# A change to a kernel

A Trainium2 kernel in Tile for eight cores. Each change is traced through the code before it is run; then its result is given, and at the end why.

## The inputs

From the reference program:

~~~python
D_MODEL = 1024
BATCH = 1
SEQ = 256
DEPTH = 2
N_A_LAYERS = DEPTH // 2
N_B_LAYERS = DEPTH - N_A_LAYERS
GDN_HEADS = 8
GDN_HEAD_DIM = D_MODEL // GDN_HEADS
GDN_WIDTH = GDN_HEADS * GDN_HEAD_DIM
CONV_K = 4
GDN_CHUNK = 64
A_IN_COLS = 4 * GDN_WIDTH + 2 * GDN_HEADS
MOBA_HEADS = 8
MOBA_HEAD_DIM = D_MODEL // MOBA_HEADS
MOBA_WIDTH = MOBA_HEADS * MOBA_HEAD_DIM
MOBA_BLOCK = 256
MOBA_TOP_K = 3
MOBA_Q_CHUNK = 32
DEEPNORM_ALPHA = (2 * DEPTH) ** 0.25
DEEPNORM_BETA = (8 * DEPTH) ** -0.25
LN_EPS = 1e-5
RMS_EPS = 1e-6
kernel_name = "yoco_gated_deltanet_moba_deepnorm"
_drawn_inputs = setup_float32
def setup_float32(seed: int = 0) -> dict:
    key = jax.random.key(0)
    ks = jax.random.split(key, 16)
    nrm = jax.random.normal
    f32 = jnp.float32
    x = nrm(ks[0], (BATCH, SEQ, D_MODEL), f32)
    a_w_in = nrm(ks[1], (N_A_LAYERS, D_MODEL, A_IN_COLS), f32) * D_MODEL ** -0.5
    a_conv_w = nrm(ks[2], (N_A_LAYERS, CONV_K, 3 * GDN_WIDTH), f32) * CONV_K ** -0.5
    a_A_log = jnp.log(jax.random.uniform(ks[3], (N_A_LAYERS, GDN_HEADS), f32, 1.0, 16.0))
    dt = jnp.exp(jax.random.uniform(ks[4], (N_A_LAYERS, GDN_HEADS), f32,
                                    math.log(1e-3), math.log(1e-1)))
    a_dt_bias = jnp.log(jnp.expm1(dt))
    a_norm_w = 1.0 + 0.02 * nrm(ks[5], (N_A_LAYERS, GDN_HEAD_DIM), f32)
    a_w_out = nrm(ks[6], (N_A_LAYERS, GDN_WIDTH, D_MODEL), f32) * GDN_WIDTH ** -0.5 * DEEPNORM_BETA
    a_ln_g = 1.0 + 0.02 * nrm(ks[7], (N_A_LAYERS, D_MODEL), f32)
    a_ln_b = 0.02 * nrm(ks[8], (N_A_LAYERS, D_MODEL), f32)
    b_w_kv = nrm(ks[9], (D_MODEL, 2 * MOBA_WIDTH), f32) * D_MODEL ** -0.5
    b_w_in = nrm(ks[10], (N_B_LAYERS, D_MODEL, 2 * MOBA_WIDTH), f32) * D_MODEL ** -0.5
    b_w_out = nrm(ks[11], (N_B_LAYERS, MOBA_WIDTH, D_MODEL), f32) * MOBA_WIDTH ** -0.5 * DEEPNORM_BETA
    b_ln_g = 1.0 + 0.02 * nrm(ks[12], (N_B_LAYERS, D_MODEL), f32)
    b_ln_b = 0.02 * nrm(ks[13], (N_B_LAYERS, D_MODEL), f32)
    return {"x": x, "a_w_in": a_w_in, "a_conv_w": a_conv_w, "a_A_log": a_A_log,
            "a_dt_bias": a_dt_bias, "a_norm_w": a_norm_w, "a_w_out": a_w_out,
            "a_ln_g": a_ln_g, "a_ln_b": a_ln_b, "b_w_kv": b_w_kv, "b_w_in": b_w_in,
            "b_w_out": b_w_out, "b_ln_g": b_ln_g, "b_ln_b": b_ln_b}
def setup_float32(seed=0):
    import zlib
    import numpy as np
    out = dict(_drawn_inputs(seed))
    spreads = {}
    factors = {'a_norm_w': 8.0, 'a_ln_g': 2.864, 'a_ln_b': 2.924, 'b_ln_g': 2.884, 'b_ln_b': 2.747}
    for name, (base, spread) in spreads.items():
        noise = np.random.default_rng([zlib.crc32(name.encode()), seed]).standard_normal(out[name].shape)
        drawn = base * np.exp(spread * noise) if base else spread * noise
        out[name] = __import__('jax').numpy.asarray(drawn.astype(out[name].dtype))
    for name, factor in factors.items():
        out[name] = (out[name] * factor).astype(out[name].dtype)
    return out
def setup_inputs():
    return {k: jnp.asarray(v).astype(jnp.bfloat16) for k, v in setup_float32(0).items()}
~~~

## The kernel

This version passes the check below.

~~~python
import numpy as np
import ml_dtypes
from concourse import mybir
import concourse.bass as bass
BF = mybir.dt.bfloat16
F32 = mybir.dt.float32
ACT = mybir.ActivationFunctionType
OP = mybir.AluOpType
AX = mybir.AxisListType
ET = mybir.EngineType
GROUPS = [list(range(8))]
ALPHA = float((2 * 2) ** 0.25)
SC = float(128 ** -0.5)
def input_shard_spec():
    return {}
def _consts():
    i = np.arange(128)
    I, J = i[:, None], i[None, :]
    low = I > J
    m2 = -1.0 * (low & (I // 2 == J // 2))
    m8 = -1.0 * (low & (I // 8 == J // 8) & (I // 2 != J // 2))
    m32 = -1.0 * (low & (I // 32 == J // 32) & (I // 8 != J // 8))
    m128 = -1.0 * (low & (I // 32 != J // 32))
    up = 1.0 * (J >= I)
    cneg = -1e30 * (J > I)
    b16 = np.concatenate([m2, m8, m32, m128, up, cneg], axis=1).astype(ml_dtypes.bfloat16)
    blk = ((1.0 / 1024) * (I % 32 == J % 32)).astype(np.float32)
    return b16, blk
def kernel(tc, ins, outs):
    nc = tc.nc
    out = outs[0]
    b16_np, blk_np = _consts()
    cb_d = nc.inline_tensor(b16_np, name="cb16")
    blk_d = nc.inline_tensor(blk_np, name="cblk")
    from contextlib import ExitStack
    with ExitStack() as st:
        sb = st.enter_context(tc.sbuf_pool(name="sb", bufs=1))
        ps = st.enter_context(tc.psum_pool(name="ps", bufs=1))
        st.enter_context(tc.manual_schedule(engines={ET.PE, ET.Activation, ET.DVE, ET.Pool, ET.SP}))
        def T(shape, dt, name):
            return sb.tile(shape, dt, name=name)
        def B(k, shape, name, dt=F32):
            return ps.tile(shape, dt, name=name, tag=f"b{k}", bufs=1)
        V, S, G, P, Y = nc.vector, nc.scalar, nc.gpsimd, nc.tensor, nc.sync
        x_sb = T([128, 4, 2, 256], BF, "x_sb")
        xv = ins["x"][0].rearrange("(a p) (q c) -> p q a c", p=128, c=256)
        Y.dma_start(out=x_sb[:, 0], in_=xv[:, 0])
        S.dma_start(out=x_sb[:, 1], in_=xv[:, 1])
        Y.dma_start(out=x_sb[:, 2], in_=xv[:, 2])
        S.dma_start(out=x_sb[:, 3], in_=xv[:, 3])
        dum = T([128, 512], BF, "dum")
        V.memset(dum[:], 0.0)
        pid = Y.partition_id()
        pidv = V.partition_id()
        WA = T([128, 4, 8, 128], BF, "WA")
        wav = ins["a_w_in"][0].rearrange("(a p) c -> p a c", p=128)
        a_off = [1024, 2048, 0, 3072]
        wab = T([128, 8, 16], BF, "wab")
        S.dma_start(out=wab[:], in_=ins["a_w_in"][0, :, 4096:4112].rearrange("(a p) c -> p a c", p=128))
        al = T([128, 2, 8], BF, "al")
        cwr = T([4, 3, 128], BF, "cwr")
        cwv = ins["a_conv_w"][0].rearrange("j (s r) -> j s r", s=3)
        for h in range(2):
            Y.dma_start(out=WA[:, 0, 4 * h:4 * h + 4], in_=wav[:, 4 * h:4 * h + 4, bass.ds(pid * 128 + a_off[0], 128)])
        Y.dma_start(out=cwr[:], in_=cwv[:, :, bass.ds(pid * 128, 128)])
        cb = T([128, 6, 128], BF, "cb")
        Y.dma_start(out=cb[:], in_=cb_d[:, :].rearrange("p (a c) -> p a c", c=128))
        M2, M8, M32, M128, UP, CNEG = (cb[:, k, :] for k in range(6))
        for s in (1, 2, 3):
            Y.dma_start(out=WA[:, s], in_=wav[:, :, bass.ds(pid * 128 + a_off[s], 128)])
        BLKt = T([128, 128], F32, "BLKt")
        Y.dma_start(out=BLKt[:], in_=blk_d[:, :])
        BLK = BLKt[:]
        nwr = T([1, 128], BF, "nwr")
        Y.dma_start(out=nwr[:], in_=ins["a_norm_w"][0:1, :])
        xres = T([128, 256], BF, "xres")
        Y.dma_start(out=xres[:], in_=ins["x"][0, bass.ds(pid * 32, 32), :].rearrange("t (j f) -> j t f", f=256))
        rows = T([128, 4, 256], BF, "rows")
        def load_rows(r, nm):
            Y.dma_start(out=rows[:, r, :], in_=ins[nm][0:1, :].rearrange("o (j f) -> j o f", f=256).to_broadcast([4, 32, 256]))
        WO1 = T([128, 8, 1024], BF, "WO1")
        wo1v = ins["a_w_out"][0].rearrange("(a p) c -> p a c", p=128)
        for a in range(4):
            Y.dma_start(out=WO1[:, 2 * a:2 * a + 2], in_=wo1v[:, 2 * a:2 * a + 2])
        WB = T([128, 4, 8, 128], BF, "WB")
        kvv = ins["b_w_kv"].rearrange("(a p) c -> p a c", p=128)
        qzv = ins["b_w_in"][0].rearrange("(a p) c -> p a c", p=128)
        Y.dma_start(out=WB[:, 0], in_=kvv[:, :, bass.ds(pid * 128, 128)])
        Y.dma_start(out=WB[:, 1], in_=qzv[:, :, bass.ds(pid * 128, 128)])
        Y.dma_start(out=WB[:, 2], in_=qzv[:, :, bass.ds(pid * 128 + 1024, 128)])
        Y.dma_start(out=WB[:, 3], in_=kvv[:, :, bass.ds(pid * 128 + 1024, 128)])
        load_rows(0, "a_ln_g")
        load_rows(1, "a_ln_b")
        WO2 = T([128, 8, 1024], BF, "WO2")
        wo2v = ins["b_w_out"][0].rearrange("(a p) c -> p a c", p=128)
        IDN = T([128, 128], BF, "IDN")
        G.memset(IDN[:], 0.0)
        G.affine_select(out=IDN[:], in_=IDN[:], compare_op=OP.not_equal, fill=1.0, base=0, pattern=[[-1, 128]], channel_multiplier=1)
        G.dma_start(out=al[:, 0, :], in_=ins["a_A_log"][0:1, :].partition_broadcast(128))
        G.dma_start(out=al[:, 1, :], in_=ins["a_dt_bias"][0:1, :].partition_broadcast(128))
        TRI = T([128, 128], F32, "TRI")
        G.memset(TRI[:], 1.0)
        G.affine_select(out=TRI[:], in_=TRI[:], compare_op=OP.is_ge, fill=0.0, base=0, pattern=[[1, 128]], channel_multiplier=-1)
        cst = T([128, 8], F32, "cst")
        V.memset(cst[:, 0:1], float(np.e))
        V.memset(cst[:, 1:2], 4e-6)
        V.memset(cst[:, 2:3], 0.0)
        V.memset(cst[:, 4:6], -0.5)
        V.memset(cst[:, 6:8], 0.5)
        ep = T([1, 2], F32, "ep")
        V.memset(ep[:, 0:1], 0.0)
        V.memset(ep[:, 1:2], 1e-5 / (ALPHA * ALPHA))
        onef = T([128, 128], F32, "onef")
        V.memset(onef[:], 1.0)
        ones = T([128, 1], BF, "ones")
        V.memset(ones[:], 1.0)
        onesq = T([128, 128], BF, "onesq")
        V.memset(onesq[:], 1.0)
        pre = T([128, 3, 260], BF, "pre")
        V.memset(pre[:, :, 0:4], 0.0)
        scr = T([128, 1], F32, "scr")
        S.activation(scr[:], cst[:, 2:3], ACT.Softplus)
        nw = [0]
        def warm(n, bk, cols=512):
            nw[0] += 1
            w = B(bk, [128, 512], f"wm{nw[0]}")
            for _ in range(n):
                P.matmul(w[:, 0:cols], dum[:, 0:128], dum[:, 0:cols], start=True, stop=True)
        def mm(o, *pairs):
            for n, (a, b) in enumerate(pairs):
                P.matmul(o, a[:], b[:], start=(n == 0), stop=(n == len(pairs) - 1))
        warm(4, 7)
        xT = T([128, 8, 256], BF, "xT")
        for q in range(4):
            if q < 3:
                pt = B(q, [128, 2, 256], f"pt{q}", BF)
                pts = [pt[:, 0, :], pt[:, 1, :]]
            else:
                pts = [B(3 + c, [128, 256], f"pt3{c}", BF)[:] for c in range(2)]
            for c in range(2):
                for t in range(2):
                    P.transpose(pts[c][:, 128 * t:128 * t + 128], x_sb[:, q, t, 128 * c:128 * c + 128], IDN[:])
            if q < 3:
                V.tensor_copy(xT[:, 2 * q:2 * q + 2, :], pt[:])
            else:
                V.tensor_copy(xT[:, 6, :], pts[0])
                S.copy(xT[:, 7, :], pts[1])
        pg = B(0, [128, 2, 16], "pg")
        for t in range(2):
            for k in range(8):
                P.matmul(pg[:, t, :], xT[:, k, 128 * t:128 * t + 128], wab[:, k, :], start=(k == 0), stop=(k == 7))
        pss = B(5, [128, 2], "pss")
        P.matmul(pss[:, 0:2], onef[0:1, :], cst[0:1, 1:2].to_broadcast([1, 2]), start=True, stop=False)
        pcw = B(1, [128, 3, 4], "pcw", BF)
        ppk = B(2, [128, 256], "ppk")
        for k in range(4):
            P.matmul(ppk[:], WA[:, 0, k, :], xT[:, k, :], start=(k == 0), stop=False)
        for s in range(3):
            P.transpose(pcw[:, s, :], cwr[:, s, :], IDN[0:4, 0:4])
        for k in range(4, 8):
            P.matmul(ppk[:], WA[:, 0, k, :], xT[:, k, :], start=False, stop=(k == 7))
        alf = T([128, 2], F32, "alf")
        V.tensor_copy(alf[:], al[:, :, bass.ds(pidv, 1)].rearrange("p a o -> p (a o)"))
        ea = T([128, 1], F32, "ea")
        G.tensor_tensor(ea[:], cst[:, 0:1], alf[:, 0:1], OP.pow)
        ga = T([128, 2], F32, "ga")
        V.tensor_scalar(ga[:], pg[:, :, bass.ds(pidv + 8, 1)].rearrange("p a o -> p (a o)"), alf[:, 1:2], None, OP.add)
        gb = T([128, 2], F32, "gb")
        V.tensor_copy(gb[:], pg[:, :, bass.ds(pidv, 1)].rearrange("p a o -> p (a o)"))
        sp = T([128, 2], F32, "sp")
        S.activation(sp[:], ga[:], ACT.Softplus)
        tb = T([128, 2], F32, "tb")
        S.activation(tb[:], gb[:], ACT.Tanh, scale=0.5)
        gg = T([128, 2], F32, "gg")
        cw = T([128, 12], F32, "cw")
        cwb = T([128, 12], BF, "cwb")
        V.tensor_copy(cw[:], pcw[:].rearrange("p s j -> p (s j)"))
        V.tensor_copy(cwb[:], pcw[:].rearrange("p s j -> p (s j)"))
        diag = T([128, 3, 4, 128], BF, "diag")
        def mkdiag(s, j0, j1):
            G.tensor_tensor(diag[:, s, j0:j1, :], IDN[:].unsqueeze(1).to_broadcast([128, j1 - j0, 128]),
                            cwb[:, 4 * s + j0:4 * s + j1].unsqueeze(2).to_broadcast([128, j1 - j0, 128]), OP.mult)
        V.tensor_scalar(gg[:], sp[:], ea[:], -1.0, OP.mult, OP.mult)
        V.tensor_scalar(diag[:, 1, 0, :], IDN[:], cw[:, 4:5], None, OP.mult)
        V.tensor_scalar(diag[:, 1, 1, :], IDN[:], cw[:, 5:6], None, OP.mult)
        mkdiag(1, 2, 4)
        V.tensor_copy(pre[:, 0, 4:260], ppk[:])
        mkdiag(2, 0, 4)
        mkdiag(0, 0, 4)
        gbc = [gg[:, t:t + 1].to_broadcast([128, 128]) for t in range(2)]
        pgr = [B(7, [128, 128], "pgr0"), B(3, [128, 128], "pgr1")]
        pgc = B(6, [128, 2], "pgc")
        P.matmul(pgc[:, 0:1], TRI[:], gg[:, 0:1], start=True, stop=True)
        P.matmul(pgc[:, 1:2], onef[:], gg[:, 0:1], start=True, stop=False)
        P.matmul(pgc[:, 1:2], TRI[:], gg[:, 1:2], start=False, stop=True)
        pck = B(2, [128, 256], "pck")
        for j in range(4):
            P.matmul(pck[:], diag[:, 1, j, :], pre[:, 0, 1 + j:257 + j], start=(j == 0), stop=(j == 3))
        P.matmul(pgr[0][:], gbc[0], TRI[:], start=True, stop=True)
        P.matmul(pgr[1][:], gbc[0], onef[:], start=True, stop=False)
        P.matmul(pgr[1][:], gbc[1], TRI[:], start=False, stop=True)
        gcc = T([128, 2], F32, "gcc")
        ngc = T([128, 2], F32, "ngc")
        V.tensor_scalar_mul(ngc[:], pgc[:], -1.0)
        V.tensor_copy(gcc[:], pgc[:])
        beta = T([128, 2], F32, "beta")
        V.tensor_scalar(beta[:], tb[:], 0.5, 0.5, OP.mult, OP.add)
        dl = T([128, 2, 128], F32, "dl")
        E = T([128, 2, 128], BF, "E")
        BD10 = T([128, 128], BF, "BD10")
        DT = T([128, 3, 128], BF, "DT")
        thk = T([128, 256], F32, "thk")
        S.activation(thk[:], pck[:], ACT.Tanh, scale=0.5)
        S.activation(dl[:, 0, :], pgr[0][:], ACT.Abs, bias=ngc[:, 0:1])
        S.activation(E[:, 0, :], dl[:, 0, :], ACT.Exp, scale=-1.0)
        S.activation(dl[:, 1, :], pgr[1][:], ACT.Abs, bias=ngc[:, 1:2])
        S.activation(E[:, 1, :], dl[:, 1, :], ACT.Exp, scale=-1.0)
        S.activation(BD10[:], pgr[0][:], ACT.Exp, scale=-1.0, bias=gcc[:, 1:2])
        S.activation(DT[:, 2, :], pgr[1][:], ACT.Exp, bias=ngc[:, 0:1])
        sT = T([128, 2, 256], BF, "sT")
        kT, qT = sT[:, 0, :], sT[:, 1, :]
        EM = T([128, 2, 128], BF, "EM")
        Eb = T([128, 2, 128], BF, "Eb")
        k2 = T([128, 256], BF, "k2")
        V.scalar_tensor_tensor(kT, thk[:], 1.0, pck[:], OP.add, OP.mult)
        V.tensor_tensor(k2[:], kT, kT, OP.mult)
        V.scalar_tensor_tensor(EM[:, 0, :], E[:, 0, :], beta[:, 0:1], M2, OP.mult, OP.mult)
        for t in (1, 0):
            G.tensor_scalar(Eb[:, t, :], E[:, t, :], beta[:, t:t + 1], None, OP.mult)
        pG = [B(4, [128, 2, 128], "pG0"), B(6, [128, 128], "pG1")]
        ppv = B(0, [128, 256], "ppv")
        def mmv(k0, k1):
            for k in range(k0, k1):
                P.matmul(ppv[:], WA[:, 1, k, :], xT[:, k, :], start=(k == 0), stop=(k == 7))
        mmv(0, 2)
        kt = [kT[:, 0:128], kT[:, 128:256]]
        mm(pG[0][:, 0, :], (kt[0], kt[0]))
        mm(pG[1][:], (kt[1], kt[1]))
        mm(pG[0][:, 1, :], (kt[1], kt[0]))
        for t in range(2):
            P.matmul(pss[:, t:t + 1], k2[:, 128 * t:128 * t + 128], ones[:], start=False, stop=(t == 1))
        mmv(2, 8)
        ppq = B(1, [128, 256], "ppq")
        def mmq(k0, k1):
            for k in range(k0, k1):
                P.matmul(ppq[:], WA[:, 2, k, :], xT[:, k, :], start=(k == 0), stop=(k == 7))
        mmq(0, 4)
        rc = T([128, 2], F32, "rc")
        V.reciprocal(rc[:], pss[:])
        V.scalar_tensor_tensor(EM[:, 1, :], E[:, 0, :], beta[:, 0:1], M8, OP.mult, OP.mult)
        C2 = [T([128, 128], BF, f"C2_{t}") for t in range(2)]
        C2t = [T([128, 128], BF, f"C2t_{t}") for t in range(2)]
        C8 = [T([128, 128], BF, f"C8_{t}") for t in range(2)]
        Ak = T([128, 2, 128], BF, "Ak")
        S.activation(Ak[:, 1, :], pG[1][:], ACT.Copy, scale=rc[:, 1:2])
        V.scalar_tensor_tensor(C2[0][:], pG[0][:, 0, :], rc[:, 0:1], EM[:, 0, :], OP.mult, OP.mult)
        V.scalar_tensor_tensor(C8[0][:], pG[0][:, 0, :], rc[:, 0:1], EM[:, 1, :], OP.mult, OP.mult)
        V.transpose(C2t[0][:], C2[0][:])
        V.tensor_tensor(Ak[:, 1, :], Ak[:, 1, :], Eb[:, 1, :], OP.mult)
        V.tensor_tensor(C2[1][:], Ak[:, 1, :], M2, OP.mult)
        V.tensor_tensor(C8[1][:], Ak[:, 1, :], M8, OP.mult)
        V.transpose(C2t[1][:], C2[1][:])
        S.copy(pre[:, 1, 4:260], ppv[:])
        X, Xt = [0, 0], [0, 0]
        for t in range(2):
            X[t], Xt[t] = T([128, 128], BF, f"X2_{t}"), T([128, 128], BF, f"X2t_{t}")
        for t in range(2):
            G.tensor_tensor(X[t][:], C2[t][:], IDN[:], OP.add)
            G.tensor_tensor(Xt[t][:], C2t[t][:], IDN[:], OP.add)
        Cm = T([128, 2, 2, 128], BF, "Cm")
        C10 = T([128, 128], BF, "C10")
        nb1 = T([128, 1], F32, "nb1")
        H = {}
        def f_ak():
            S.activation(Ak[:, 0, :], pG[0][:, 0, :], ACT.Copy, scale=rc[:, 0:1])
            G.tensor_tensor(Ak[:, 0, :], Ak[:, 0, :], Eb[:, 0, :], OP.mult)
            G.tensor_tensor(Cm[:, 0], Ak[:], M32.unsqueeze(1).to_broadcast([128, 2, 128]), OP.mult)
            G.tensor_tensor(rk[:], rc[:], cst[:, 6:8], OP.pow)
            G.tensor_tensor(bvk[:], rk[:], beta[:], OP.mult)
            G.tensor_tensor(Cm[:, 1], Ak[:], M128.unsqueeze(1).to_broadcast([128, 2, 128]), OP.mult)
            G.tensor_tensor(DT[:, 0:2, :], E[:], UP.unsqueeze(1).to_broadcast([128, 2, 128]), OP.mult)
        rk = T([128, 2], F32, "rk")
        bvk = T([128, 2], F32, "bvk")
        def f_vconv(t):
            def f():
                if t == 0:
                    H["pcv"] = B(0, [128, 2, 128], "pcv")
                for j in range(4):
                    P.matmul(H["pcv"][:, t, :], pre[:, 1, 1 + j + 128 * t:129 + j + 128 * t], diag[:, 2, j, :], start=(j == 0), stop=(j == 3))
            return f
        def f_thv():
            H["thv"] = T([128, 2, 128], F32, "thv")
            S.activation(H["thv"][:], H["pcv"][:], ACT.Tanh, scale=0.5)
        bv = T([128, 2, 128], BF, "bv")
        def f_v2():
            vs = T([128, 2, 128], F32, "vs")
            V.scalar_tensor_tensor(vs[:], H["thv"][:], 1.0, H["pcv"][:], OP.add, OP.mult)
            for t in range(2):
                G.tensor_scalar(bv[:, t, :], vs[:, t, :], bvk[:, t:t + 1], None, OP.mult)
        def f_ppq(h):
            return lambda: mmq(4 + 2 * h, 6 + 2 * h)
        def f_qpre():
            S.copy(pre[:, 2, 4:260], ppq[:])
        def f_c10():
            V.tensor_scalar_mul(nb1[:], beta[:, 1:2], -1.0)
            V.tensor_scalar(BD10[:], BD10[:], nb1[:], None, OP.mult)
            V.scalar_tensor_tensor(C10[:], pG[0][:, 1, :], rc[:, 1:2], BD10[:], OP.mult, OP.mult)
        def f_qconv(t):
            def f():
                if t == 0:
                    H["pcq"] = B(1, [128, 256], "pcq")
                for j in range(4):
                    P.matmul(H["pcq"][:, 128 * t:128 * t + 128], diag[:, 0, j, :], pre[:, 2, 1 + j + 128 * t:129 + j + 128 * t], start=(j == 0), stop=(j == 3))
            return f
        def f_thq():
            H["thq"] = T([128, 256], F32, "thq")
            S.activation(H["thq"][:], H["pcq"][:], ACT.Tanh, scale=0.5)
        q2 = T([128, 256], BF, "q2")
        def f_q2():
            V.scalar_tensor_tensor(qT, H["thq"][:], 1.0, H["pcq"][:], OP.add, OP.mult)
        def f_qsq():
            S.activation(q2[:], qT, ACT.Square, scale=0.256)
        PT = T([128, 3, 128], BF, "PT")
        def f_pP():
            H["pP"] = B(4, [128, 3, 128], "pP")
            for n, (j, i) in enumerate([(0, 0), (1, 1), (0, 1)]):
                P.matmul(H["pP"][:, n, :], kT[:, 128 * j:128 * j + 128], qT[:, 128 * i:128 * i + 128], start=True, stop=True)
        def f_pt():
            V.tensor_tensor(PT[:, 1, :], H["pP"][:, 1, :], DT[:, 1, :], OP.mult)
        def f_pt2():
            V.tensor_tensor(PT[:, 0, :], H["pP"][:, 0, :], DT[:, 0, :], OP.mult)
            V.tensor_tensor(PT[:, 2, :], H["pP"][:, 2, :], DT[:, 2, :], OP.mult)
        eps2 = T([128, 2], F32, "eps2")
        nwf = T([128, 1], F32, "nwf")
        def f_eps():
            H["pe2"] = pe2 = B(6, [128, 3], "pe2")
            for t in range(2):
                P.matmul(pe2[:, t:t + 1], q2[:, 128 * t:128 * t + 128], ones[:], start=True, stop=True)
            P.matmul(pe2[:, 2:3], nwr[:], ones[0:1, :], start=True, stop=True)
        def f_eps2():
            pe2 = H["pe2"]
            V.tensor_scalar_add(eps2[:], pe2[:, 0:2], 2.62144e-7)
            V.tensor_scalar_mul(nwf[:], pe2[:, 2:3], 0.5 * float(128 ** 0.5) / ALPHA)
        thz = T([128, 2, 128], F32, "thz")
        zs = T([128, 2, 128], F32, "zs")
        def f_zproj(t):
            def f():
                H[f"pz{t}"] = B((0, 1)[t], [128, 128], f"pz{t}")
                for k in range(8):
                    P.matmul(H[f"pz{t}"][:], xT[:, k, 128 * t:128 * t + 128], WA[:, 3, k, :], start=(k == 0), stop=(k == 7))
            return f
        def f_thz(t):
            def f():
                S.activation(thz[:, t, :], H[f"pz{t}"][:], ACT.Tanh, scale=0.5)
            return f
        def f_zs(t):
            V.scalar_tensor_tensor(zs[:, t, :], thz[:, t, :], 1.0, H[f"pz{t}"][:], OP.add, OP.mult)
        plan = {"N0": [f_ak, f_ppq(0)], "Y0": [f_ppq(1)], "X0": [f_vconv(0), f_qpre], "N1": [f_vconv(1), f_thv], "Y1": [f_qconv(0), f_c10],
                "X1": [f_qconv(1), f_thq, f_v2], "N2": [f_q2], "Y2": [f_pP, f_pt, f_qsq], "K": [f_pt2], "L0": [f_eps, f_zproj(0), f_thz(0), f_eps2],
                "L1": [f_zproj(1), f_thz(1)]}
        def fill(key):
            for f in plan[key]:
                f()
        BV, BS = (2, 5), (3, 7)
        def sbt(name, t):
            return T([128, 128], BF, f"{name}_{t}")
        N, Nt, R, Yy, Yt = [0, 0], [0, 0], [0, 0], [0, 0], [0, 0]
        for lv in range(3):
            for t in range(2):
                C = C8[t][:] if lv == 0 else Cm[:, lv - 1, t, :]
                pv, px = B(BV[t], [128, 128], f"pNt{lv}_{t}"), B(BS[t], [128, 128], f"pN{lv}_{t}")
                if lv == 0:
                    mm(px[:], (IDN, C), (C2t[t], C))
                    mm(pv[:], (C, IDN), (C, C2t[t]))
                else:
                    mm(pv[:], (C, Xt[t]))
                    mm(px[:], (Xt[t], C))
                N[t], Nt[t] = sbt(f"N{lv}", t), sbt(f"Nt{lv}", t)
                V.tensor_copy(Nt[t][:], pv[:])
                S.copy(N[t][:], px[:])
            fill(f"N{lv}")
            for t in range(2):
                last = lv == 2 and t == 1
                pv, px = B(BV[t], [128, 128], f"pY{lv}_{t}"), B(BS[t], [128, 3, 128], f"pR{lv}_{t}")
                mm(pv[:], (Nt[t], X[t]))
                mm(px[:, 0, :], (N[t], Nt[t]))
                mm(px[:, 1, :], (IDN, Xt[t]), (X[t], Nt[t]))
                if last:
                    mm(px[:, 2, :], (Nt[t], N[t]))
                RY = T([128, 3, 128], BF, f"RY{lv}_{t}")
                Yy[t] = sbt(f"Y{lv}", t)
                V.tensor_tensor(Yy[t][:], pv[:], X[t][:], OP.add)
                n = 3 if last else 2
                S.copy(RY[:, 0:n, :], px[:, 0:n, :])
                R[t], Yt[t] = RY[:, 0, :], RY[:, 1, :]
                if last:
                    N2 = RY[:, 2, :]
            fill(f"Y{lv}")
            if lv == 2:
                break
            for t in range(2):
                pv, px = B(BV[t], [128, 128], f"pXt{lv}_{t}"), B(BS[t], [128, 128], f"pX{lv}_{t}")
                mm(pv[:], (Yy[t], R[t]))
                mm(px[:], (IDN, Yy[t]), (R[t], Yy[t]))
                X[t], Xt[t] = sbt(f"X{lv}", t), sbt(f"Xt{lv}", t)
                V.tensor_tensor(Xt[t][:], pv[:], Yt[t], OP.add)
                S.copy(X[t][:], px[:])
            fill(f"X{lv}")
        pk1 = B(7, [128, 2, 128], "pk1")
        py0 = B(5, [128, 2, 128], "py0")
        PT00, PT11, PT01 = PT[:, 0, :], PT[:, 1, :], PT[:, 2, :]
        mm(py0[:, 0, :], (Yt[0], bv[:, 0, :]))
        mm(py0[:, 1, :], (Yt[1], bv[:, 1, :]))
        mm(pk1[:, 0, :], (Yt[1], C10))
        mm(pk1[:, 1, :], (IDN, PT11), (N2, PT11))
        y0 = T([128, 2, 128], BF, "y0")
        KQ = T([128, 2, 128], BF, "KQ")
        V.tensor_copy(y0[:], py0[:])
        fill("K")
        S.copy(KQ[:], pk1[:])
        fill("L0")
        pu = B(2, [128, 2, 128], "pu")
        pm = B(3, [128, 128], "pm")
        mm(pu[:, 0, :], (R[0], y0[:, 0, :]))
        mm(pu[:, 1, :], (R[1], y0[:, 1, :]))
        mm(pm[:], (IDN, PT01), (KQ[:, 0, :], KQ[:, 1, :]))
        U = T([128, 2, 128], BF, "U")
        M1 = T([128, 128], BF, "M1")
        V.tensor_tensor(U[:], pu[:], y0[:], OP.add)
        S.copy(M1[:], pm[:])
        fill("L1")
        pO = [B(5, [128, 128], "pO0"), B(7, [128, 128], "pO1")]
        mm(pO[0][:], (PT00, U[:, 0, :]))
        mm(pO[1][:], (M1, U[:, 0, :]), (PT11, U[:, 1, :]))
        warm(6, 6)
        CA = 160
        HC = [slice(0, CA), slice(CA, 256)]
        ss = T([128, 2], F32, "ss")
        rr = T([128, 2], F32, "rr")
        se = T([128, 2], F32, "se")
        oS = T([128, 8, 32], BF, "oS")
        dr = T([128, 2, 128], BF, "dr")
        og = T([128, 2, 128], BF, "og")
        jk = [T([128, 128], BF, f"jk{t}") for t in range(2)]
        S.activation(jk[0][:], pO[0][:], ACT.Square, accum_out=ss[:, 0:1])
        S.activation(jk[1][:], pO[1][:], ACT.Square, accum_out=ss[:, 1:2])
        f_zs(0)
        V.tensor_tensor(se[:], ss[:], eps2[:], OP.add)
        f_zs(1)
        G.tensor_tensor(rr[:], se[:], cst[:, 4:6], OP.pow)
        for t in range(2):
            V.tensor_tensor(og[:, t, :], pO[t][:], zs[:, t, :], OP.mult)
        V.tensor_scalar(dr[:, 0, :], IDN[:], rr[:, 0:1], None, OP.mult)
        V.tensor_scalar(dr[:, 1, :], IDN[:], rr[:, 1:2], None, OP.mult)
        for t in range(2):
            poT = B(2 + t, [128, 128], f"poT{t}")
            P.matmul(poT[:], og[:, t, :], dr[:, t, :], start=True, stop=True)
            dst = oS[:, 4 * t:4 * t + 4, :].rearrange("p s t -> p (s t)")
            if t == 0:
                S.activation(dst, poT[:], ACT.Copy, scale=nwf[:])
            else:
                V.tensor_scalar(dst, poT[:], nwf[:], None, OP.mult)
        def alltoall(dst, src):
            with tc.collective(replica_groups=GROUPS, shared_outs=[dst[:]], sems=1) as cc:
                (recv,) = cc.sems
                inc = cc.remote_dma_broadcast_einops(dst[:], src[:], remote_sem=recv, rearrange="R p S f -> S p R f")
                cc.wait_inc(recv, inc, acquire=[dst[:]])
        def allgather(dsts, srcs, pat):
            with tc.collective(replica_groups=GROUPS, shared_outs=[d[:] for d in dsts], sems=len(dsts)) as cc:
                incs = [cc.remote_dma_broadcast_einops(d[:], s[:], remote_sem=r, repeat=pat) for d, s, r in zip(dsts, srcs, cc.sems)]
                for d, r, i in zip(dsts, cc.sems, incs):
                    cc.wait_inc(r, i, acquire=[d[:]])
        def stat_bank(name, bk):
            pst = B(bk, [128, 2], "pst" + name)
            P.matmul(pst[:], onef[0:1, :], ep[0:1, :], start=True, stop=False)
            return pst
        oR = T([128, 8, 32], BF, "oR")
        alltoall(oR, oS)
        S.activation(scr[:], cst[:, 0:1], ACT.Sqrt)
        def out_proj(src, W, py):
            for c in range(2):
                for h in range(8):
                    for j in range(4):
                        P.matmul(py[c][32 * j:32 * j + 32, :], src[:, h, :], W[:, h, 256 * j + HC[c].start:256 * j + HC[c].stop],
                                 start=False, stop=(h == 7))
        py1 = [B(4 + c, [128, HC[c].stop - HC[c].start], f"py1{c}") for c in range(2)]
        for c in range(2):
            P.matmul(py1[c][:], IDN[:], xres[:, HC[c]], start=True, stop=False)
        pxt = [B(c, [128, 128], f"pxt{c}") for c in range(2)]
        for c in range(2):
            P.matmul(pxt[c][:], rows[:, 1, 128 * c:128 * c + 128], IDN[:], start=True, stop=False)
        pst1 = stat_bank("1", 3)
        warm(2, 6)
        out_proj(oR, WO1, py1)
        V.tensor_copy(WO2[:, 0:4, 0:1], oR[:, 0, 0:4].unsqueeze(2))
        for a in range(2):
            Y.dma_start(out=WO2[:, 2 * a:2 * a + 2], in_=wo2v[:, 2 * a:2 * a + 2])
        def ln_stats(py, name, pst, fill):
            st_ = T([128, 2, 2], F32, "st" + name)
            for c in range(2):
                n = HC[c].stop - HC[c].start
                junk = T([128, n], BF, f"jk{name}{c}")
                if c == 0:
                    V.reduce_sum(st_[:, c, 0:1], py[c][:], axis=AX.X)
                    S.activation(junk[:], py[c][:], ACT.Square, accum_out=st_[:, c, 1:2])
                else:
                    junk2 = T([128, n], F32, f"jl{name}{c}")
                    V.tensor_scalar(junk2[:], py[c][:], 1.0, None, OP.mult, OP.add, accum_out=st_[:, c, 0:1])
                    V.scalar_tensor_tensor(junk[:], junk2[:], 1.0, junk2[:], OP.mult, OP.mult, accum_out=st_[:, c, 1:2])
                P.matmul(pst[:], BLK, st_[:, c, :], start=False, stop=(c == 1))
            if fill:
                warm(fill, 7)
            nmv = T([128, 1], F32, "nmv" + name)
            nme = T([128, 1], F32, "nme" + name)
            V.tensor_scalar(nme[:], pst[:, 0:1], pst[:, 0:1], -1.0, OP.mult, OP.mult)
            V.tensor_scalar(nmv[:], pst[:, 0:1], -1.0, None, OP.mult)
            sd = T([128, 1], F32, "sd" + name)
            S.activation(sd[:], pst[:, 1:2], ACT.Sqrt, bias=nme[:])
            return nmv, sd
        nmv1, sd1 = ln_stats(py1, "1", pst1, 4)
        rs1 = T([128, 1], F32, "rs1")
        ub = T([128, 256], BF, "ub")
        dl1 = T([128, 128], BF, "dl1")
        def centred(o, py, nmv, gain, c):
            V.scalar_tensor_tensor(o[:, HC[c]], py[c][:], nmv[:], gain[:, HC[c]], OP.add, OP.mult)
        centred(ub, py1, nmv1, rows[:, 0, :], 0)
        V.reciprocal(rs1[:], sd1[:])
        V.tensor_scalar(dl1[:], IDN[:], rs1[:], None, OP.mult)
        centred(ub, py1, nmv1, rows[:, 0, :], 1)
        xall = [T([128, 4, 8, 32], BF, f"xall{c}") for c in range(2)]
        xnT = [T([128, 4, 32], BF, f"xnT{c}") for c in range(2)]
        for c in range(2):
            P.matmul(pxt[c][:], ub[:, 128 * c:128 * c + 128], dl1[:], start=False, stop=True)
            dst = xnT[c][:].rearrange("p j t -> p (j t)")
            if c == 0:
                V.tensor_copy(dst, pxt[c][:])
            else:
                S.copy(dst, pxt[c][:])
        S.activation(scr[:], cst[:, 2:3], ACT.Exp)
        halves = [(c, slice(2 * h, 2 * h + 2)) for c in range(2) for h in range(2)]
        allgather([xall[c][:, h] for c, h in halves], [xnT[c][:, h] for c, h in halves], "R p j t -> S p j R t")
        warm(5, 7)
        x1 = T([128, 256], F32, "x1")
        u1 = T([128, 256], F32, "u1")
        x1h = T([128, 256], BF, "x1h")
        x1l = T([128, 256], BF, "x1l")
        for c in range(2):
            centred(u1, py1, nmv1, rows[:, 0, :], c)
        V.scalar_tensor_tensor(x1[:], u1[:], rs1[:], rows[:, 1, :], OP.mult, OP.add)
        V.tensor_copy(x1h[:], x1[:])
        V.tensor_tensor(x1l[:], x1[:], x1h[:], OP.subtract)
        pS0 = B(4, [128, 128], "pS0")
        pS1 = B(6, [128, 256], "pS1")
        P.matmul(pS0[:], IDN[:], CNEG, start=True, stop=False)
        P.matmul(pS1[:, 128:256], IDN[:], CNEG, start=True, stop=False)
        pk = B(0, [128, 256], "pk")
        pq = B(1, [128, 256], "pq")
        pvb = [B(2, [128, 128], "pvb0"), B(7, [128, 128], "pvb1")]
        pz2 = B(3, [128, 256], "pz2")
        def proj(p, s, c, h):
            for j in (2 * h, 2 * h + 1):
                P.matmul(p[:], WB[:, s, 2 * j + c, :], xall[c][:, j].rearrange("p r t -> p (r t)"),
                         start=(c == 0 and j == 0), stop=(c == 1 and j == 3))
        def projv(t):
            for k in range(8):
                P.matmul(pvb[t][:], xall[k % 2][:, k // 2, 4 * t:4 * t + 4, :].rearrange("p r t -> p (r t)"), WB[:, 3, k, :],
                         start=(k == 0), stop=(k == 7))
        for c in range(2):
            for h in range(2):
                proj(pk, 0, c, h)
                proj(pq, 1, c, h)
        V.tensor_copy(WO2[:, 4:8, 0:1], xall[1][:, 0, 0, 0:4].unsqueeze(2))
        for a in range(2, 4):
            Y.dma_start(out=WO2[:, 2 * a:2 * a + 2], in_=wo2v[:, 2 * a:2 * a + 2])
        load_rows(2, "b_ln_g")
        load_rows(3, "b_ln_b")
        kq = T([128, 2, 256], BF, "kq")
        V.tensor_copy(kq[:, 0, :], pk[:])
        S.activation(kq[:, 1, :], pq[:], ACT.Copy, scale=SC)
        proj(pz2, 2, 0, 0)
        proj(pz2, 2, 0, 1)
        kb = [kq[:, 0, 0:128], kq[:, 0, 128:256]]
        qb = [kq[:, 1, 0:128], kq[:, 1, 128:256]]
        P.matmul(pS0[:], qb[0], kb[0], start=False, stop=True)
        P.matmul(pS1[:, 128:256], qb[1], kb[1], start=False, stop=True)
        P.matmul(pS1[:, 0:128], qb[1], kb[0], start=True, stop=True)
        nm = T([128, 2], F32, "nm")
        V.reduce_max(nm[:, 0:1], pS0[:], axis=AX.X, negate=True)
        V.reduce_max(nm[:, 1:2], pS1[:], axis=AX.X, negate=True)
        proj(pz2, 2, 1, 0)
        proj(pz2, 2, 1, 1)
        Pe = T([128, 3, 128], BF, "Pe")
        sm = T([128, 2], F32, "sm")
        S.activation(Pe[:, 0, :], pS0[:], ACT.Exp, bias=nm[:, 0:1], accum_out=sm[:, 0:1])
        S.activation(Pe[:, 1:3, :].rearrange("p a b -> p (a b)"), pS1[:], ACT.Exp, bias=nm[:, 1:2], accum_out=sm[:, 1:2])
        thz2 = T([128, 256], F32, "thz2")
        zs2 = T([128, 256], F32, "zs2")
        zr = T([128, 256], F32, "zr")
        S.activation(thz2[:], pz2[:], ACT.Tanh, scale=0.5)
        rsm = T([128, 2], F32, "rsm")
        dgs = T([128, 2, 128], BF, "dgs")
        vB = T([128, 2, 128], BF, "vB")
        PT2 = T([128, 3, 128], BF, "PT2")
        pT0 = B(0, [128, 2, 128], "pT0")
        pT1 = B(1, [128, 128], "pT1")
        pbc = B(4, [128, 2, 128], "pbc")
        projv(0)
        mm(pT0[:, 0, :], (Pe[:, 0, :], IDN))
        projv(1)
        mm(pT1[:], (Pe[:, 1, :], IDN))
        mm(pT0[:, 1, :], (Pe[:, 2, :], IDN))
        V.reciprocal(rsm[:, 0:1], sm[:, 0:1])
        V.tensor_copy(vB[:, 0, :], pvb[0][:])
        V.tensor_scalar(dgs[:, 0, :], IDN[:], rsm[:, 0:1], None, OP.mult)
        V.reciprocal(rsm[:, 1:2], sm[:, 1:2])
        V.scalar_tensor_tensor(zs2[:], thz2[:], 1.0, pz2[:], OP.add, OP.mult)
        V.tensor_scalar(dgs[:, 1, :], IDN[:], rsm[:, 1:2], None, OP.mult)
        for t in range(2):
            P.matmul(pbc[:, t, :], onesq[:], dgs[:, t, :], start=True, stop=True)
        S.copy(vB[:, 1, :], pvb[1][:])
        V.tensor_copy(PT2[:, 0:2, :], pT0[:])
        S.copy(PT2[:, 2, :], pT1[:])
        pO2 = [B(5, [128, 128], "pO20"), B(6, [128, 128], "pO21")]
        mm(pO2[0][:], (vB[:, 0, :], PT2[:, 0, :]))
        mm(pO2[1][:], (vB[:, 0, :], PT2[:, 2, :]), (vB[:, 1, :], PT2[:, 1, :]))
        V.tensor_tensor(zr[:], zs2[:], pbc[:].rearrange("p a b -> p (a b)"), OP.mult)
        oS2 = T([128, 8, 32], BF, "oS2")
        for t in range(2):
            V.scalar_tensor_tensor(oS2[:, 4 * t:4 * t + 4, :].rearrange("p s t -> p (s t)"), pO2[t][:], 0.5 / ALPHA,
                                   zr[:, 128 * t:128 * t + 128], OP.mult, OP.mult)
        S.activation(scr[:], cst[:, 0:1], ACT.Sqrt)
        oR2 = T([128, 8, 32], BF, "oR2")
        alltoall(oR2, oS2)
        py2 = [B(2 + c, [128, HC[c].stop - HC[c].start], f"py2{c}") for c in range(2)]
        for c in range(2):
            P.matmul(py2[c][:], IDN[:], x1h[:, HC[c]], start=True, stop=False)
            P.matmul(py2[c][:], IDN[:], x1l[:, HC[c]], start=False, stop=False)
        pst2 = stat_bank("2", 4)
        warm(3, 6)
        out_proj(oR2, WO2, py2)
        nmv2, sd2 = ln_stats(py2, "2", pst2, 0)
        u2 = T([128, 256], F32, "u2")
        rs2 = T([128, 1], F32, "rs2")
        for c in range(2):
            centred(u2, py2, nmv2, rows[:, 2, :], c)
        V.reciprocal(rs2[:], sd2[:])
        x2 = T([128, 256], BF, "x2")
        V.scalar_tensor_tensor(x2[:], u2[:], rs2[:], rows[:, 3, :], OP.mult, OP.add)
        xo = T([128, 8, 256], BF, "xo")
        blocks = [slice(32 * j, 32 * j + 32) for j in range(4)]
        allgather([xo[b] for b in blocks], [x2[b] for b in blocks], "R p f -> S p R f")
        ov = out[0].rearrange("(r t) (j f) -> j t r f", t=32, f=256)
        for j in range(4):
            Y.dma_start(out=ov[j], in_=xo[blocks[j]])
~~~

## The check

Each version is built for the chip and then run in the instruction-level simulator with its race detector on. The run must end, and the outputs must be finite and agree with the reference within bounds. A version can fail by a data race, a semaphore race, a deadlock, NaN or inf, wrong values, a read of memory that it has not written, or a refusal by the build. The simulator fills memory that was never written with NaN and refuses most reads of bytes that still belong to an earlier tile. Tile gives a tile its slot at its first write; tiles of one tag take their slots in the order in which the code first writes them, while other ready work may be reordered; a deadlock over slots is found when the kernel is built.

## Change 1, to the kernel above

~~~diff
--- before.py
+++ after.py
@@ -87,10 +87,10 @@
         qzv = ins["b_w_in"][0].rearrange("(a p) c -> p a c", p=128)
         Y.dma_start(out=WB[:, 0], in_=kvv[:, :, bass.ds(pid * 128, 128)])
         Y.dma_start(out=WB[:, 1], in_=qzv[:, :, bass.ds(pid * 128, 128)])
+        load_rows(0, "a_ln_g")
+        load_rows(1, "a_ln_b")
         Y.dma_start(out=WB[:, 2], in_=qzv[:, :, bass.ds(pid * 128 + 1024, 128)])
         Y.dma_start(out=WB[:, 3], in_=kvv[:, :, bass.ds(pid * 128 + 1024, 128)])
-        load_rows(0, "a_ln_g")
-        load_rows(1, "a_ln_b")
         WO2 = T([128, 8, 1024], BF, "WO2")
         wo2v = ins["b_w_out"][0].rearrange("(a p) c -> p a c", p=128)
         IDN = T([128, 128], BF, "IDN")
@@ -328,8 +328,8 @@
         def f_pt():
             V.tensor_tensor(PT[:, 1, :], H["pP"][:, 1, :], DT[:, 1, :], OP.mult)
         def f_pt2():
+            V.tensor_tensor(PT[:, 2, :], H["pP"][:, 2, :], DT[:, 2, :], OP.mult)
             V.tensor_tensor(PT[:, 0, :], H["pP"][:, 0, :], DT[:, 0, :], OP.mult)
-            V.tensor_tensor(PT[:, 2, :], H["pP"][:, 2, :], DT[:, 2, :], OP.mult)
         eps2 = T([128, 2], F32, "eps2")
         nwf = T([128, 1], F32, "nwf")
         def f_eps():
@@ -343,10 +343,11 @@
             V.tensor_scalar_mul(nwf[:], pe2[:, 2:3], 0.5 * float(128 ** 0.5) / ALPHA)
         thz = T([128, 2, 128], F32, "thz")
         zs = T([128, 2, 128], F32, "zs")
-        def f_zproj(t):
+        def f_zproj(t, k0=0, k1=8):
             def f():
-                H[f"pz{t}"] = B((0, 1)[t], [128, 128], f"pz{t}")
-                for k in range(8):
+                if k0 == 0:
+                    H[f"pz{t}"] = B(t, [128, 128], f"pz{t}")
+                for k in range(k0, k1):
                     P.matmul(H[f"pz{t}"][:], xT[:, k, 128 * t:128 * t + 128], WA[:, 3, k, :], start=(k == 0), stop=(k == 7))
             return f
         def f_thz(t):
@@ -356,8 +357,8 @@
         def f_zs(t):
             V.scalar_tensor_tensor(zs[:, t, :], thz[:, t, :], 1.0, H[f"pz{t}"][:], OP.add, OP.mult)
         plan = {"N0": [f_ak, f_ppq(0)], "Y0": [f_ppq(1)], "X0": [f_vconv(0), f_qpre], "N1": [f_vconv(1), f_thv], "Y1": [f_qconv(0), f_c10],
-                "X1": [f_qconv(1), f_thq, f_v2], "N2": [f_q2], "Y2": [f_pP, f_pt, f_qsq], "K": [f_pt2], "L0": [f_eps, f_zproj(0), f_thz(0), f_eps2],
-                "L1": [f_zproj(1), f_thz(1)]}
+                "X1": [f_qconv(1), f_thq, f_v2], "N2": [f_q2], "Y2": [f_pP, f_pt, f_qsq], "K": [f_pt2], "L0": [f_zproj(0, 0, 4)],
+                "L1": [f_eps, f_zproj(0, 4), f_thz(0), f_eps2]}
         def fill(key):
             for f in plan[key]:
                 f()
@@ -432,6 +433,7 @@
         pO = [B(5, [128, 128], "pO0"), B(7, [128, 128], "pO1")]
         mm(pO[0][:], (PT00, U[:, 0, :]))
         mm(pO[1][:], (M1, U[:, 0, :]), (PT11, U[:, 1, :]))
+        f_zproj(1)()
         warm(6, 6)
         CA = 160
         HC = [slice(0, CA), slice(CA, 256)]
@@ -444,6 +446,7 @@
         jk = [T([128, 128], BF, f"jk{t}") for t in range(2)]
         S.activation(jk[0][:], pO[0][:], ACT.Square, accum_out=ss[:, 0:1])
         S.activation(jk[1][:], pO[1][:], ACT.Square, accum_out=ss[:, 1:2])
+        f_thz(1)()
         f_zs(0)
         V.tensor_tensor(se[:], ss[:], eps2[:], OP.add)
         f_zs(1)
@@ -490,12 +493,13 @@
         for c in range(2):
             P.matmul(pxt[c][:], rows[:, 1, 128 * c:128 * c + 128], IDN[:], start=True, stop=False)
         pst1 = stat_bank("1", 3)
+        warm(5, 6)
+        out_proj(oR, WO1, py1)
         warm(2, 6)
-        out_proj(oR, WO1, py1)
         V.tensor_copy(WO2[:, 0:4, 0:1], oR[:, 0, 0:4].unsqueeze(2))
         for a in range(2):
             Y.dma_start(out=WO2[:, 2 * a:2 * a + 2], in_=wo2v[:, 2 * a:2 * a + 2])
-        def ln_stats(py, name, pst, fill):
+        def ln_stats(py, name, pst, fill, between=None):
             st_ = T([128, 2, 2], F32, "st" + name)
             for c in range(2):
                 n = HC[c].stop - HC[c].start
@@ -510,6 +514,8 @@
                 P.matmul(pst[:], BLK, st_[:, c, :], start=False, stop=(c == 1))
             if fill:
                 warm(fill, 7)
+            if between:
+                between()
             nmv = T([128, 1], F32, "nmv" + name)
             nme = T([128, 1], F32, "nme" + name)
             V.tensor_scalar(nme[:], pst[:, 0:1], pst[:, 0:1], -1.0, OP.mult, OP.mult)
@@ -601,26 +607,28 @@
         dgs = T([128, 2, 128], BF, "dgs")
         vB = T([128, 2, 128], BF, "vB")
         PT2 = T([128, 3, 128], BF, "PT2")
-        pT0 = B(0, [128, 2, 128], "pT0")
+        pT0 = B(0, [128, 1, 128], "pT0")
+        pT0b = B(5, [128, 128], "pT0b")
         pT1 = B(1, [128, 128], "pT1")
         pbc = B(4, [128, 2, 128], "pbc")
         projv(0)
         mm(pT0[:, 0, :], (Pe[:, 0, :], IDN))
         projv(1)
         mm(pT1[:], (Pe[:, 1, :], IDN))
-        mm(pT0[:, 1, :], (Pe[:, 2, :], IDN))
+        mm(pT0b[:], (Pe[:, 2, :], IDN))
+        G.scalar_tensor_tensor(zs2[:], thz2[:], 1.0, pz2[:], OP.add, OP.mult)
         V.reciprocal(rsm[:, 0:1], sm[:, 0:1])
+        V.tensor_copy(PT2[:, 0, :], pT0[:, 0, :])
+        V.reciprocal(rsm[:, 1:2], sm[:, 1:2])
         V.tensor_copy(vB[:, 0, :], pvb[0][:])
-        V.tensor_scalar(dgs[:, 0, :], IDN[:], rsm[:, 0:1], None, OP.mult)
-        V.reciprocal(rsm[:, 1:2], sm[:, 1:2])
-        V.scalar_tensor_tensor(zs2[:], thz2[:], 1.0, pz2[:], OP.add, OP.mult)
-        V.tensor_scalar(dgs[:, 1, :], IDN[:], rsm[:, 1:2], None, OP.mult)
+        for t in range(2):
+            V.tensor_scalar(dgs[:, t, :], IDN[:], rsm[:, t:t + 1], None, OP.mult)
         for t in range(2):
             P.matmul(pbc[:, t, :], onesq[:], dgs[:, t, :], start=True, stop=True)
         S.copy(vB[:, 1, :], pvb[1][:])
-        V.tensor_copy(PT2[:, 0:2, :], pT0[:])
+        V.tensor_copy(PT2[:, 1, :], pT0b[:])
         S.copy(PT2[:, 2, :], pT1[:])
-        pO2 = [B(5, [128, 128], "pO20"), B(6, [128, 128], "pO21")]
+        pO2 = [B(0, [128, 128], "pO20"), B(6, [128, 128], "pO21")]
         mm(pO2[0][:], (vB[:, 0, :], PT2[:, 0, :]))
         mm(pO2[1][:], (vB[:, 0, :], PT2[:, 2, :]), (vB[:, 1, :], PT2[:, 1, :]))
         V.tensor_tensor(zr[:], zs2[:], pbc[:].rearrange("p a b -> p (a b)"), OP.mult)
@@ -636,13 +644,16 @@
             P.matmul(py2[c][:], IDN[:], x1h[:, HC[c]], start=True, stop=False)
             P.matmul(py2[c][:], IDN[:], x1l[:, HC[c]], start=False, stop=False)
         pst2 = stat_bank("2", 4)
-        warm(3, 6)
+        warm(5, 7)
         out_proj(oR2, WO2, py2)
-        nmv2, sd2 = ln_stats(py2, "2", pst2, 0)
+        pg2 = T([128, 256], F32, "pg2")
+        def scaled():
+            for c in range(2):
+                V.tensor_tensor(pg2[:, HC[c]], py2[c][:], rows[:, 2, HC[c]], OP.mult)
+        nmv2, sd2 = ln_stats(py2, "2", pst2, 0, scaled)
         u2 = T([128, 256], F32, "u2")
         rs2 = T([128, 1], F32, "rs2")
-        for c in range(2):
-            centred(u2, py2, nmv2, rows[:, 2, :], c)
+        V.scalar_tensor_tensor(u2[:], rows[:, 2, :], nmv2[:], pg2[:], OP.mult, OP.add)
         V.reciprocal(rs2[:], sd2[:])
         x2 = T([128, 256], BF, "x2")
         V.scalar_tensor_tensor(x2[:], u2[:], rs2[:], rows[:, 3, :], OP.mult, OP.add)
~~~

### Trace

1. The hunks, in the diff's order.
 - Loads: `load_rows(0..1)` move ahead of the loads of `WB[:, 2]` and `WB[:, 3]` on the SP queue. The destinations are unchanged.
 - `f_pt2`: the two DVE products into `PT[:, 2]` and `PT[:, 0]` swap.
 - `f_zproj` gains a k range. `pz0` is still in tag b0 and `pz1` in tag b1.
 - `plan`: L0 holds `f_zproj(0, 0, 4)`. L1 holds `f_eps`, `f_zproj(0, 4)`, `f_thz(0)` and `f_eps2`. `f_zproj(1)` follows the `pO` matmuls, and `f_thz(1)` follows the two Squares.
 - Warm-ups: `warm(5, 6)` before `out_proj(oR, WO1, py1)`, then `warm(2, 6)` after it.
 - `ln_stats` gains a `between` callback.
 - Softmax tail: `pT0` becomes [128, 1, 128] in b0, and a new `pT0b` sits in b5. `zs2` moves from V to G. DVE copies are reordered, and `pO20` moves from b5 to b0.
 - Second norm: `warm(5, 7)` replaces `warm(3, 6)`. `pg2` is a new F32 [128, 256] tile, and `u2` is formed in one instruction.

2. Load order. Is a row read before it arrives? `rows[:, 1, ...]` is first read by the `pxt` matmuls and `rows[:, 0, :]` by `centred`. Both come in program order after the DMAs, and Tile places a wait on a DMA's tile. The same holds for `WB[:, 2]` and `WB[:, 3]`, read in `proj(pz2, 2, ...)` and `projv`. The bytes and names are the same.

3. `f_pt2` swap. The two products write different thirds of `PT` and read different thirds of `pP` and `DT`. The readers, `mm(pm[:], (IDN, PT01), ...)` and `mm(pO[0][:], (PT00, ...))`, both come after `fill("K")`.

4. Split `f_zproj(0)`. At L0, k0 = 0 creates `pz0` in b0 and issues k = 0, 1, 2, 3 with start only at k = 0. At L1, k0 = 4 skips creation and issues k = 4..7 with stop at 7. Does another start clear the bits of bank 0 in between? The matmuls between are `pu` (b2), `pm` (b3) and `pe2` (b6). The Trainium skill's PSUM page says a `first_mm` matmul clears only its own 2 KiB bank, so the partial sum in b0 survives. The previous b0 tile, `pcv`, was last read by `f_v2` in X1.

5. `f_eps` at L1. `pe2` takes b6 after `pG1`, whose last reader is the `Ak[:, 1, :]` activation, long past. `q2` comes from `f_qsq` in Y2. `eps2` is written by `f_eps2` in L1, and its reader `V.tensor_tensor(se[:], ss[:], eps2[:], OP.add)` follows. `nwf` is read later still. `warm(6, 6)` takes b6 after `f_eps2` has been issued on V, and V waits there only on PE work issued earlier, so no cycle forms.

6. `f_zproj(1)` after `pO`. `pz1` takes b1 after `pcq`, last read by `f_q2` at N2. ScalarE issues Square, Square, then `f_thz(1)`. V issues `f_zs(0)`, `se`, `f_zs(1)`. `f_zs(1)` reads `thz[:, 1, :]` and `pz1`, both written by code placed earlier. The later `pxt` tiles in b0 and b1 follow these reads.

7. Warm-ups. Each call makes a fresh tile named by `nw[0]`. b6 at this point holds only earlier warm-up tiles, and `py1` is in b4 and b5. Nothing reads the warm-up output. `dum` was cleared by the memset.

8. Softmax tail, the moved `zs2`:
 `G.scalar_tensor_tensor(zs2[:], thz2[:], 1.0, pz2[:], OP.add, OP.mult)`.
 The operands: `zs2` and `thz2` are `T([128, 256], F32, ...)`, so SBUF. `pz2 = B(3, [128, 256], "pz2")` is a tile of `ps`, opened by `tc.psum_pool`, so it is PSUM bank 3. `G` is `nc.gpsimd`.
 Question: does any line copy `pz2` into SBUF under that name first? The only uses are `proj(pz2, 2, ...)`, the Tanh `S.activation(thz2[:], pz2[:], ...)`, and this line. No rebinding exists, so GpSimd reads PSUM directly. The skill's PSUM page states that GpSimd cannot touch PSUM, with no read port, and that a GpSimd operation with a PSUM operand fails the back end's verifier ("GPSIMD Instructions cannot access PSUM"). The engine is named explicitly, not `nc.any`, so nothing reroutes it. The line is unconditional. The kernel's other G compute operations read only SBUF tiles such as `Ak`, `rc`, `vs` and `se`, so none of them shows this form being accepted.

9. The rest of that hunk. `pT0b` takes b5 after `py11`, last read by `centred(u1, ...)`. `pO20` takes b0 after `pT0`, read by `V.tensor_copy(PT2[:, 0, :], pT0[:, 0, :])`, which is placed before. PE then waits for V, and V's chain up to that copy waits only on earlier PE and ACT work. `PT2[:, 1, :]` is filled from `pT0b` before `pO2[1]` reads it. The banks carry no fault.

10. Second norm. `pg2` = py2·g by DVE, with one PSUM input. `u2 = rows·nmv2 + pg2` = g·(py2 − mean), since `nmv` is −mean. That equals the old `centred` result. `scaled` covers columns 0..159 and 160..255, so all 256 are written before the read. `pg2` adds only 1 KiB per partition. `warm(5, 7)` uses b7 after `pvb1`, read by `S.copy(vB[:, 1, :], ...)`.

11. Weighing. The reordered norms, the split accumulation and the bank moves trace through without a race or a slot cycle. One fault stands: the GpSimd instruction with the PSUM input `pz2`. It does not depend on the schedule, and it is met while the kernel is being built, ahead of any simulated value. The forecast is a refusal by the build at the `zs2` line.

Verdict before the run: the build refuses it (chance of passing: 2 in 100).

### Result

The version was refused by the build.

~~~text
ValueError: I-884: Engine Pool is invalid for TensorScalarPtr instruction. Must be DVE. A scalar_tensor_tensor runs only on the Vector engine (DVE), and the compiler refuses the program. Use nc.vector.scalar_tensor_tensor
~~~

## Trying a fix

Step 8 named the right line but gave another ground. The message, I-884, objects to the instruction and not to the operand `pz2`: a `scalar_tensor_tensor`, which it calls TensorScalarPtr, runs only on the Vector engine, and Pool is invalid for it. The change set this off by moving the `zs2` line from `V` to `G`. The repair has to issue it from the Vector engine. Another GpSimd form would still meet the PSUM input `pz2`, which the Trainium skill's PSUM page rules out. The line can stay where the change put it: `proj(pz2, ...)` and the Tanh into `thz2` are already issued, and `zr` is formed later. Every other printed `scalar_tensor_tensor` is on `V`, so no second place needs mending.

~~~diff
--- before.py
+++ after.py
@@ -617,5 +617,5 @@
         mm(pT1[:], (Pe[:, 1, :], IDN))
         mm(pT0b[:], (Pe[:, 2, :], IDN))
-        G.scalar_tensor_tensor(zs2[:], thz2[:], 1.0, pz2[:], OP.add, OP.mult)
+        V.scalar_tensor_tensor(zs2[:], thz2[:], 1.0, pz2[:], OP.add, OP.mult)
         V.reciprocal(rsm[:, 0:1], sm[:, 0:1])
         V.tensor_copy(PT2[:, 0, :], pT0[:, 0, :])
~~~

The Vector engine accepts this instruction, and it has one PSUM input, `pz2`. The new risk is a wait cycle: VectorE now holds at `zs2` before the copy that frees `pT0` for `pO20`. It waits only for the PE projections and the Tanh, both issued earlier, so none forms. No memory is added. A fault hidden by the refusal could lie in the split `pz0` or the new `pT0b`, but their banks and reads are in order. Chance of passing: 93 in 100.

The patched version passed the check.

The run confirms that the build accepts the `zs2` line on the Vector engine and that the rest of the change passes with it; no hunk was tested alone, and the patched version was not run on a chip. The patch cures the fault. It gives up the move of `zs2` to GpSimd and puts that instruction ahead of the reciprocals and the `pT0` copy on VectorE. The code shows no other place to mend.

## Why change 1 failed

The rule that decides the case comes from the message: an opcode belongs to certain engines, and `G` names Pool outright, so nothing reroutes it. Before the change the line was `V.scalar_tensor_tensor`, and the `G` lines used only `tensor_tensor`, `tensor_scalar`, `memset` and `affine_select` on SBUF tiles, and `dma_start` into the tile `al`. The PSUM rule of step 8 would forbid the operand as well, but no run shows it raised.

On a chip. The build refuses this version, so no program exists and nothing reaches a chip.

The trace in hindsight. The outcome and the line were right, but the rule was not the one that the message gives. Step 8 decided the forecast: it tested the operands' memory and never the opcode against the engine. Step 11's "One fault stands: the GpSimd instruction with the PSUM input" names the right instruction but gives only the operand as its ground; the line breaks two rules and the message reports the other one. Recounted, the bank, range and size figures of steps 2 to 10 agree with the code. The refused build settled nothing about those steps; the patched version passed with their orders and banks in place, which bears them out together and not one by one.

To carry over. When a change moves an instruction to another engine, check first that the engine runs that opcode at all (here `scalar_tensor_tensor` is for the Vector engine only), then that the engine can reach each operand's memory (GpSimd cannot reach PSUM).
